# A change to a kernel

A Trainium2 kernel in raw Bass. Each change is traced through the code before it is run; then its result is given, and at the end why.

## The inputs

From the reference program:

~~~python
D_MODEL = 1024
BATCH = 1
SEQ = 512
DEPTH = 2
GRID_W = 64
CTX_LEN = 256
N_MIXERS = 2
RMS_EPS = 1e-6
RW_HEAD = 64
RW_WIDTH = D_MODEL
RW_HEADS = RW_WIDTH // RW_HEAD
W_LORA = 64
A_LORA = 64
RW_IN_COLS = 4 * RW_WIDTH + 2 * (W_LORA + A_LORA)
RW_MIX_COLS = 3 * RW_WIDTH + 2 * (W_LORA + A_LORA)
GN_EPS = 64e-5
DA_HEADS = 8
DA_HEAD = 64
DA_VHEAD = 2 * DA_HEAD
DA_QW = DA_HEADS * 2 * DA_HEAD
DA_VW = DA_HEADS * DA_VHEAD
DA_GW = DA_VW
DA_IN_COLS = 2 * DA_QW + DA_VW + DA_GW
SUBLN_EPS = 1e-5
ROPE_THETA = 10000.0
ROPE_FREQS = DA_HEAD // 4
Q_BLOCK = 128
N_A = (DEPTH + 1) // 2
N_B = DEPTH // 2
EPS = 1e-6
N_MOD = 9
GROUP_W = 256
MIX_W = 4 * GROUP_W
FNET_HEADS = 4
FNET_HD = GROUP_W // FNET_HEADS
MLA_HEADS = 4
QK_NOPE = 64
QK_ROPE = 32
AXIS_ROPE = QK_ROPE // 2
V_HD = 64
Q_RANK = 192
KV_RANK = 128
ROPE_BASE = 10000.0
SGU_HEADS = 4
SGU_HD = GROUP_W // SGU_HEADS
SGU_CHUNK = 128
POOL_WINDOWS = (2, 4, 8, 16)
POOL_GROUPS = len(POOL_WINDOWS)
D_FF = 2816
OFF_F = 0
def setup_inputs(seed=0):
    out = dict(first_inputs(seed))
    for name, value in second_inputs(seed + 1).items():
        if name != "x":
            out[name + "_2"] = value
    return out
def setup_inputs(seed=0):
    import zlib
    import numpy as np
    out = dict(_drawn_inputs(seed))
    spreads = {}
    factors = {'norm_g': 6.042,
     'rw_w2': 44.588,
     'rw_a0': 7.036,
     'rw_a2': 7.198,
     'rw_gn_g': 64.0,
     'rw_gn_b': 64.0,
     'da_qn': 42.377,
     'da_kn': 49.826,
     'da_lam': 8.0,
     'da_subln': 177.336,
     'ctx_2': 64.0,
     'c_ctx_2': 20.191,
     'g_ffn1_2': 21.368,
     'g_q_2': 200.0,
     'w_uq_2': 10.314,
     'g_kv_2': 200.0,
     'g_sgu_2': 29.208,
     'b_sgu_2': 200.0,
     's_pool_2': 22.52,
     'g_ffn2_2': 22.216,
     'rw_kk': 6.877,
     'b_ada_2': 8.0,
     'w13_ffn1_2': 4.157,
     'w2_ffn1_2': 4.194,
     'g_mix_2': 6.58,
     'w_in_2': 2.972,
     'w_fnet_2': 23.799,
     'w_ukv_2': 3.398,
     'w_sgu_2': 8.0,
     'w_pool_2': 8.0,
     'w_out_2': 2.939,
     'w13_ffn2_2': 4.161,
     'w2_ffn2_2': 4.17}
    for name, (base, spread) in spreads.items():
        noise = np.random.default_rng([zlib.crc32(name.encode()), seed]).standard_normal(out[name].shape)
        drawn = base * np.exp(spread * noise) if base else spread * noise
        out[name] = jnp.asarray(drawn.astype(out[name].dtype))
    for name, factor in factors.items():
        out[name] = (out[name] * factor).astype(out[name].dtype)
    return out
~~~

## The kernel

This version passes the check below. Parts that the changes do not touch are left out, as marked.

~~~python
import math
from contextlib import ExitStack
import concourse.bass as bass
import numpy as np
from concourse import mybir
from concourse.alu_op_type import AluOpType as ALU
F32 = mybir.dt.float32
F32R = mybir.dt.float32r
ACT = mybir.ActivationFunctionType
AX = mybir.AxisListType.X
P = 128
D = 1024
KT = D // P
LAT = 512
CTX = 256
T = LAT + CTX
NB = T // P
# ... lines 18 to 20 left out
PAIRS = 8
D_FF = 2816
DA_HEADS = 8
FT = D_FF // P
DEPTH = 2
# ... lines 26 to 31 left out
ORDER = (
# ... lines 33 to 59 left out
        up = (col // (2 * n) == row // (2 * n)) & (col % (2 * n) >= n) & (row % (2 * n) < n)
# ... lines 61 to 73 left out
        cos, sin = np.ones((P, LAT), np.float32), np.zeros((P, LAT), np.float32)
# ... lines 75 to 89 left out
    for name, L in (("dft_lat", LAT), ("dft_ctx", CTX)):
# ... lines 91 to 97 left out
        for c0, L in BOTH:
# ... lines 99 to 104 left out
    out, at = {}, 0
# ... lines 106 to 215 left out
        self.name, self.base, self.per = name, 1, 1
    def at(self, i, k):
        return self.per * i + (self.base + k)
# ... lines 219 to 221 left out
    def mark(self, ins, sig=None):
        sig = sig or self.own
        ins.then_inc(sig.h, 1)
        self.count[sig] = self.count.get(sig, 0) + 1
        return sig
    def __call__(self, ins, sig=None):
        sig = self.mark(ins, sig)
        self.eng.wait_ge(sig.h, sig.at(self.i, self.count[sig]))
    def end(self, before={}):
# ... lines 231 to 234 left out
    def __init__(self, K, C, at, buf, sum_banks, pair=False):
        self.K, self.C, self.at, self.buf, self.sum_banks, self.pair = K, C, at, [b[:, 0:C] for b in buf], sum_banks, pair
# ... lines 237 to 276 left out
        at = self.sum_at(p) + t[0]
# ... lines 278 to 288 left out
        mm, PS, ones = self.K.nc.tensor.matmul, self.K.PS, self.K.const("ones")[:, 0:1]
# ... lines 290 to 305 left out
                ins = self.K.nc.tensor.transpose(PS[:, self.at + t * P:self.at + t * P + P], self.rec[:, t:t + 1].broadcast_to([P, P]), self.K.const("ident"))
# ... lines 307 to 312 left out
class Kernel:
    def __init__(self, nc, stack, dram):
# ... lines 315 to 326 left out
        self.PS = stack.enter_context(nc.psum_tensor("banks", [P, 8 * PSUM_BANK], F32))
# ... lines 328 to 341 left out
        self.mixer_at = (self.nc.sbuf_base + 31) // 32 * 32
        self.HN = self.sb(scope, f"x_normed_{tag}", KT * T)
        self.ring = self.sb(scope, f"weight_ring_{tag}", 2 * FT * 256)
# ... lines 345 to 355 left out
            self.nc.tensor.matmul(self.PS[:, b * 512:b * 512 + 256], self.const("ident"), self.consts[:, 0:256], start=True, stop=True)
    def sig(self, name, per=1):
        s = self.signals[name]
        s.per = per
        return s
    def advance(self, turns, *sigs):
        for s in sigs:
            s.base += s.per * turns
# ... lines 364 to 367 left out
        at, n = self.const_at[name]
        return self.consts[:, at:at + n]
    def par(self, name):
        at, n = PARAM_AT[name]
# ... lines 372 to 375 left out
        out, at = [], 0
# ... lines 377 to 381 left out
    def opening(self):
        nc, PS = self.nc, self.PS
        X, HN = self.x3(self.X), self.x3(self.HN)
        TILES, HK = 4, KT // 2
        order = (0, 2, 1, 3)
# ... lines 387 to 389 left out
        tile_at = (4608, 8704, 12800, 20480)
# ... lines 391 to 395 left out
        sil = self.small[:, 128:128 + 32 * KT].rearrange("p (k n) -> p k n", n=32)
        rows = self.ring[:, 4352:4352 + 2 * P].rearrange("p (s n) -> p s n", n=P)
# ... lines 398 to 402 left out
        ident, ones, eps = self.const("ident"), self.const("ones"), self.const("eps")[:, 0:1]
        bank = lambda b, n=512: PS[:, b * 512:b * 512 + n]
        row_bank, rstd_bank = bank(6, P), 4
        turn_bank = lambda s: bank((3, 7)[s % 2], P)
        mm, tt = nc.tensor.matmul, nc.vector.tensor_tensor
# ... lines 408 to 411 left out
        w_ready = [sig(f"first_w_ready{n}", 16) for n in range(TILES)]
        silu_ready, zeroed = sig("silu_ready"), sig("silu_zeroed")
        rows_done, rows_copied, turned, added = sig("ada_row_done0", 4), sig("ada_row_copied0"), sig("ada_transposed0"), sig("ada_tile_out0")
# ... lines 415 to 422 left out
        w_hi, w_lo, of_keys = sig("rw_w_hi", 4), sig("rw_w_lo", 4), (slice(P, 2 * P), slice(0, P))
# ... lines 424 to 511 left out
                def take_rows(n):
                    act.wait_ge(rows_done.h, rows_done.at(n, 4))
                    if n >= 2:
                        act.wait_ge(turned.h, turned.at(n - 2, 1))
                    nc.scalar.copy(rows[:, n % 2], row_bank).then_inc(rows_copied.h, 1)
# ... lines 517 to 630 left out
    def linear(self, name, x, segs, gate, C_norm, norm_at, also):
        nc, PS, X = self.nc, self.PS, self.x3(self.X)
        C, G = segs[-1][0] + segs[-1][1], 4
# ... lines 634 to 639 left out
        src = self.dram[name]
        norm_buf = [self.arena[:, 20480 + T * n:20480 + T * n + T] for n in range(3)]
        norm = RowNorm(self, C_norm, norm_at, norm_buf, (0, 1))
        sig, mm = self.sig, nc.tensor.matmul
        w_ready, own = [sig("w_ready0", 16), sig("w_ready1", 16)], sig("dve_order")
        w_hi, w_lo, y_hi, y_lo = sig("w_hi_ready0"), sig("w_lo_ready0"), sig("x_hi_ready"), sig("x_lo_ready")
        tile_done, tile_out = sig("tile_done0"), sig("group_out0")
        bank = lambda m, c0, n: PS[:, 2 * (m % 4) * 512 + c0:2 * (m % 4) * 512 + c0 + n]
# ... lines 648 to 765 left out
    def ffn(self, layer, which, segs, m, gain, tag, following):
        nc, PS, X = self.nc, self.PS, self.x3(self.X)
        C = segs[-1][0] + segs[-1][1]
# ... lines 769 to 796 left out
        order, held = [], []
# ... lines 798 to 821 left out
            ("w_hi", RING * 512, F32R), ("w_lo", RING * 512, F32R), ("ffn_tiles", 3 * 384 + 2 * T, F32),
# ... lines 823 to 837 left out
        tt, stt, mm = nc.vector.tensor_tensor, nc.vector.scalar_tensor_tensor, nc.tensor.matmul
        bank = lambda b, n=H: PS[:, b * 512:b * 512 + n]
# ... lines 840 to 844 left out
        w_ready = [sig(f"w_ready{s}", 16) for s in range(2)]
# ... lines 846 to 1235 left out
    def rwkv(self):
        nc, PS = self.nc, self.PS
        blk, ident = self.const("head_ones"), self.const("ident")
# ... lines 1239 to 1262 left out
        with_own, without = (E2[:, 0, :, 1:65], E2[:, 1, :, 0:64]), (E2[:, 0, :, 0:64], E2[:, 1, :, 1:65])
# ... lines 1264 to 1267 left out
        MK = [t.rearrange("p (b h d w n) -> p b h d w n", b=3, h=2, d=2, w=2) for t in (MK0, MK1)]
# ... lines 1269 to 1279 left out
        bank = lambda b, n=512: PS[:, b * 512:b * 512 + n]
# ... lines 1281 to 1286 left out
        w_ready, lw_ready, pads, more_ready = [sig(n, 16) for n in ("pair_w_ready", "pair_w_ready_r", "pair_w_ready_v", "pair_w_ready_g")], sig("lora_w_ready", 16), sig("pads_zeroed"), sig("pair_params_ready")
# ... lines 1288 to 1294 left out
        am_done, am_masked = sig("am_done", 24), sig("am_masked", 6)
# ... lines 1296 to 1311 left out
        ada_ready, ada_rest = [sig(f"ada_w_ready{s}", 16) for s in range(4)], sig("ada_w_rest", 16)
        rows_done, rows_copied, turned, cols_taken = sig("ada_row_done0", 4), sig("ada_row_copied0"), sig("ada_transposed0"), sig("ada_columns_taken")
        ada_added, back = sig("ada_tile_out0"), sig("residual_loaded", 64)
        w_hi, w_lo, y_stashed, y_back = sig("rw_w_hi", 4), sig("rw_w_lo", 4), sig("y_stashed", 16), sig("y_back", 16)
        ADA = 8
        HK = KT // 2
# ... lines 1318 to 1321 left out
        ada_w = lambda n, kt: ada_at[n % 4][:, kt] if n % 4 != 2 or kt < HK else ada_late[:, kt - HK]
        sil = self.small[:, 128:128 + 32 * KT].rearrange("p (k n) -> p k n", n=32)
        rows = spare[:, 0:2 * P].rearrange("p (s n) -> p s n", n=P)
# ... lines 1325 to 1329 left out
        mm, tt, stt = nc.tensor.matmul, nc.vector.tensor_tensor, nc.vector.scalar_tensor_tensor
# ... lines 1331 to 1335 left out
        with nc.Block() as block:
            @block.sync
            def _(sp):
# ... lines 1339 to 1350 left out
                last, early = PAIRS - 1, slice(0, 3)
# ... lines 1352 to 1379 left out
            def _(pool):
# ... lines 1381 to 1384 left out
                for i in range(PAIRS):
                    for j in range(3):
                        for e in range(2):
                            raw = MK[e][:, j].rearrange("p h d w n -> p h (d w n)")
# ... lines 1389 to 1395 left out
            def _(pe):
# ... lines 1397 to 1429 left out
                def broadcast(b, stat, done):
                    for n in range(NB):
                        for h in range(2):
                            ins = mm(PS[half(h), b * 512 + n * P:b * 512 + n * P + P], stat[:, 2 * n + h:2 * n + h + 1].broadcast_to([P, HD]),
                                     ident, start=True, stop=True)
# ... lines 1435 to 1526 left out
                def first_products(i, e, j):
                    for q in range(4):
                        d, src, ba, col = q % 2, (kb, bb)[q // 2], 4 * e + 2 * (q // 2), 128 * (q % 2)
# ... lines 1530 to 1674 left out
                def scan_of(i, fill):
# ... lines 1676 to 1678 left out
                    for n, (s, d) in enumerate(steps):
                        if n >= 2:
                            pe.wait_ge(state_ready.h, state_ready.at(i, n - 1))
                        to, before = ORDER[d][s], ORDER[d][s - 1]
# ... lines 1683 to 1689 left out
                    for c in range(NCH):
                        ds_ = [d for d in range(2) if ORDER[d][0] != c]
                        for d in ds_:
                            before = ORDER[d][ORDER[d].index(c) - 1]
# ... lines 1694 to 1721 left out
            def _(act):
                def take_rows(n):
                    act.wait_ge(rows_done.h, rows_done.at(n, 4))
                    if n >= 2:
                        act.wait_ge(turned.h, turned.at(n - 2, 1))
                    nc.scalar.copy(rows[:, n % 2], bank(6, P)).then_inc(rows_copied.h, 1)
                def take_columns(n):
                    act.wait_ge(turned.h, turned.at(n, 1))
                    nc.scalar.copy(mods[:, 4 * n:4 * n + 4], bank(7, P).rearrange("p (j c) -> p j c", c=32)[:, :, 0:2]).then_inc(cols_taken.h, 1)
# ... lines 1731 to 1776 left out
                def blocks_of(i):
# ... lines 1778 to 1800 left out
                    def take_hats(e, b, n, bnk, m):
                        src, dst = banks2(bnk) if n == 2 else bank(bnk).unsqueeze(1), kbb[e][:, b:b + n]
# ... lines 1803 to 1842 left out
            def _(dve):
# ... lines 1844 to 1970 left out
                def blocks_of(i, L):
                    heads = lambda m: m.unsqueeze(1).broadcast_to([P, 2, *m.shape[1:]])
                    for j in range(3):
                        for e in range(2):
                            dve.wait_ge(am_done.h, am_done.at(i, 4 * (2 * j + e) + 4))
                            src = banks2(4 * e + 2)
# ... lines 1977 to 2032 left out
                dve.wait_ge(cols_taken.h, cols_taken.at(ADA - 1, 1))
# ... lines 2034 to 2046 left out
    def diff_attention(self, gain, shift, scale_by):
        nc, PS = self.nc, self.PS
        HN = self.x3(self.HN)
        blk, ones, ident, eps = (self.const(n) for n in ("head_ones", "ones", "ident", "eps"))
# ... lines 2051 to 2053 left out
        QT, HEADS, QK_N = LAT // P, DA_HEADS, LAT + T
        Yf, rope, QKf, raw, sq, VGf, Pf, attn, AT, O, On, junk, lams, ada_w, rows = self.carve(
            self.arena, [8 * LAT, 2 * LAT, 2 * QK_N, QK_N, QK_N, 2 * 1280, 4 * T, 2 * T, 2 * T, LAT, LAT, P, 392, 4096, 2 * P])
        Y = Yf.rearrange("p (k n) -> p k n", n=LAT)
        cos, sin = rope[:, 0:LAT], rope[:, LAT:2 * LAT]
        part = lambda t: (t[:, 0:LAT], t[:, LAT:QK_N])
        QK = [part(QKf[:, s * QK_N:s * QK_N + QK_N]) for s in range(2)]
        raw, sq = part(raw), part(sq)
# ... lines 2062 to 2066 left out
        AT = AT.rearrange("p (s t n) -> p s t n", s=2, n=P)
        O, On = (t.rearrange("p (q n) -> p q n", n=P) for t in (O, On))
        W = self.ring[:, 0:4096].rearrange("p (k n) -> p k n", n=512)
        at_ring, landing = KT * T, 44672
# ... lines 2071 to 2083 left out
        bank = lambda b, n=512: PS[:, b * 512:b * 512 + n]
        ada_w = ada_w.rearrange("p (k n) -> p k n", n=512)
        W_free = [self.ring[:, 4096 * s:4096 * s + 4096].rearrange("p (k n) -> p k n", n=512) for s in range(2)]
        rows = rows.rearrange("p (s n) -> p s n", n=P)
# ... lines 2088 to 2094 stand in the diff
        gain_ready, hat_ready, hn_ready = sig("da_gain_ready"), sig("da_hat_ready"), sig("da_normed_ready")
        lam_loaded, lam_sums, lam_exps, lam_row, lam_bc = sig("lam_loaded", 32), sig("lam_sums"), sig("lam_exps"), sig("lam_row"), sig("lam_broadcast")
        lam_ready = sig("lam_ready")
        w_ready = [sig(f"da_w_ready{n}", 16) for n in range(3)]
        x_hi, w_hi, w_lo = sig("da_x_hi"), sig("da_w_hi", 4), sig("da_w_lo", 4)
        x_lo = [sig("da_x_lo"), sig("da_x_lo_odd")]
        k_done, q_done, vg_done = sig("k_projected"), sig("q_projected"), sig("vg_projected", NB)
        k_copied, q_copied, vg_copied, gate_ready = sig("k_taken"), sig("q_taken"), sig("vg_taken", NB), sig("da_gate_ready")
        stat_done, std_ready, rec_ready, bc_done = sig("qk_sums_done"), sig("qk_std_ready"), sig("qk_rstd_ready"), sig("qk_rstd_broadcast")
        k_wide = sig("k_rstd_wide")
        k_normed, rot_done, roped = sig("qk_normed"), sig("qk_rotated", 2), sig("qk_roped", 2)
        s_done, max_ready, p_ready, attn_ready = sig("scores_done", 2 * QT), sig("max_ready", QT), sig("probs_ready", 2 * QT), sig("attn_ready", QT)
        pt_done, at_ready, pv_done, pv_taken = sig("attn_transposed", QT), sig("attn_t_ready", QT), sig("pv_done", QT), sig("pv_taken", QT)
        ostd_ready, on_ready, ot_done, head_done = sig("out_std_ready"), sig("out_normed"), sig("out_transposed"), sig("head_done")
        silu_ready, sil_zeroed, ada_added = sig("silu_ready"), sig("silu_zeroed"), sig("ada_tile_out0")
        ada_ready, rows_done, rows_copied = sig("ada_w_ready0", 16), sig("ada_row_done0", 4), sig("ada_row_copied0")
# ... lines 2111 to 2121 stand in the diff
            @block.sync
            def _(sp):
                def head_weights(i, n):
                    if i < HEADS:
                        done, count = ((k_done, 1), (q_done, 1), (vg_done, NB))[n]
                        cols = (COLS[0], COLS[1], slice(2 * P, 4 * P))[n]
                        sp.wait_ge(done.h, done.at(i - 1, count))
# ... lines 2129 to 2138 stand in the diff
                ada_weights(0)
                sp.wait_ge(hat_ready.h, hat_ready.at(0, KT))
                sp.dma_start(self.x3(self.X)[:, :, LAT:T], self.dram["ctx2_t"]).then_inc(context_loaded.h, 16)
                ada_weights(1)
                head_weights(1, 0)
                head_weights(1, 1)
# ... lines 2145 to 2159 stand in the diff
            @block.tensor
            def _(pe):
                def triple(o, wh, wl, xh, xl, kt):
                    mm(o, wh, xh, start=kt == 0, stop=False)
                    mm(o, wh, xl, start=False, stop=False)
                    return mm(o, wl, xh, start=False, stop=kt == KT - 1)
                def first_projections():
                    for step in range(KT + 3):
                        if step < KT:
                            if step == 0:
                                pe.wait_ge(w_lo.h, w_lo.at(0, 1))
# ... lines 2171 to 2176 left out
                        if 0 <= step - 2 < KT:
                            if step == 2:
                                pe.wait_ge(w_lo.h, w_lo.at(0, 2))
# ... lines 2180 to 2183 left out
                        if step >= 3:
                            if step == 3:
                                pe.wait_ge(w_lo.h, w_lo.at(0, 3))
                            ins = triple(bank(1, CTX), WH[:, step - 3, COLS[2]], WL[:, step - 3, COLS[2]], XH[step - 3][:, LAT:T], XL[:, step - 3, LAT:T], step - 3)
                            if step - 3 == KT - 1:
                                ins.then_inc(vg_done.h, 1)
                            yield 0.36
                    pe.wait_ge(w_lo.h, w_lo.at(0, 4))
                    pe.wait_ge(k_copied.h, k_copied.at(0, 1))
                    for n in range(1, 3):
                        if n == 2:
                            pe.wait_ge(vg_copied.h, vg_copied.at(0, 1))
# ... lines 2196 to 2201 left out
                def tokens(n):
                    for kt in range(KT):
                        t = slice((n - 1) * P, n * P)
                        ins = triple(bank(6 + n % 2, 256), XH[kt][:, t], XL[:, kt, t], WH[:, kt, 2 * P:4 * P], WL[:, kt, 2 * P:4 * P], kt)
                        if kt == KT - 1:
                            ins.then_inc(vg_done.h, 1)
                        yield 0.36
                def values_turned():
                    for t in range(2):
                        ins = nc.tensor.transpose(bank(7)[:, t * P:t * P + P], turned_v[:, t * P:t * P + P], ident)
                    ins.then_inc(vg_done.h, 1)
                def first_rest():
                    for n in range(3, NB - 1):
                        pe.wait_ge(vg_copied.h, vg_copied.at(0, n - 1))
# ... lines 2216 to 2218 left out
                def projections(i):
# ... lines 2220 to 2227 left out
                    pe.wait_ge(w_lo.h, w_lo.at(i, 2))
# ... lines 2229 to 2236 left out
                    pe.wait_ge(w_lo.h, w_lo.at(i, 3))
                    for n in range(NB):
                        if n == 1:
                            pe.wait_ge(w_lo.h, w_lo.at(i, 4))
                            pe.wait_ge(std_ready.h, std_ready.at(i, 1))
                        if n >= 2:
                            pe.wait_ge(vg_copied.h, vg_copied.at(i, n - 1))
                        if n == 0:
                            for kt in range(KT):
                                ins = triple(bank(6, CTX), WH[:, kt, COLS[2]], WL[:, kt, COLS[2]], XH[kt][:, LAT:T], XL[:, kt, LAT:T], kt)
                                if kt == KT - 1:
                                    ins.then_inc(vg_done.h, 1)
# ... lines 2249 to 2258 left out
                def rotate(i, j, b):
                    if j:
                        pe.wait_ge(k_normed.h, k_normed.at(i, 1))
                    else:
                        pe.wait_ge(q_copied.h, q_copied.at(i, 1))
                    mm(bank(b), rot, QK[i % 2][j][:, 0:LAT], start=True, stop=True).then_inc(rot_done.h, 1)
                def scores(i, q):
                    if q:
                        pe.wait_ge(p_ready.h, p_ready.at(i, 2 * q))
                    else:
                        pe.wait_ge(roped.h, roped.at(i, 2))
                    for c0, n in BOTH:
                        for c in range(2):
                            ins = mm(bank(2 * c, T)[:, c0:c0 + n], QK[i % 2][0][half(c), q * P:q * P + P], QK[i % 2][1][half(c), c0:c0 + n],
# ... lines 2273 to 2275 left out
                def transposes(i, q):
                    pe.wait_ge(attn_ready.h, attn_ready.at(i, q + 1))
                    if q:
                        pe.wait_ge(pv_taken.h, pv_taken.at(i, q))
# ... lines 2280 to 2286 stand in the diff
                def values(i, q):
# ... lines 2288 to 2310 stand in the diff
                        ins = nc.tensor.transpose(bank(4)[:, q * P:q * P + P], On[:, q], ident)
                    ins.then_inc(ot_done.h, 1)
                def pull(fill, us):
                    while us > 0:
                        us -= next(fill, 99)
                self.keep_awake(0, 4)
                fill = first_projections()
                pull(fill, 8.4)
                pe.wait_ge(silu_ready.h, silu_ready.at(0, 1))
                ada_rows(0)
                pull(fill, 8.2)
                pe.wait_ge(lam_row.h, lam_row.at(0, 1))
                mm(bank(2, 1), ones[0:1, :], lrow[:, 5:6], start=True, stop=True).then_inc(lam_bc.h, 1)
                ada_turn(0)
# ... lines 2325 to 2343 stand in the diff
                    scores(i, 0)
                    pull(fill, 5.5)
                    if i:
                        out_transposes(i - 1)
                    pull(fill, 2.7)
                    scores(i, 1)
                    transposes(i, 0)
                    pull(fill, 5.5)
                    values(i, 0)
# ... lines 2353 to 2363 stand in the diff
                    pull(fill, 2.8)
                    transposes(i, 3)
                    if not last:
                        rotate(i + 1, 0, 1)
                        rotate(i + 1, 1, 0)
                    pull(fill, 99)
                    values(i, 3)
                pe.wait_ge(pv_taken.h, pv_taken.at(HEADS - 1, QT))
                ada_turn(ADA - 1)
                out_transposes(HEADS - 1)
            @block.scalar
            def _(act):
                def take_rows(n):
# ... lines 2377 to 2386 stand in the diff
                    nc.scalar.copy(raw[1], bank(6, T)).then_inc(k_copied.h, 1)
                def take_q(i):
                    act.wait_ge(q_done.h, q_done.at(i, 1))
                    nc.scalar.activation(sq[0], bank(6 if i else 0), ACT.Square)
                    nc.scalar.activation(QK[i % 2][0], bank(6 if i else 0), ACT.Copy, scale=self.par("da_qn")).then_inc(q_copied.h, 1)
# ... lines 2392 to 2394 left out
                def widen(i):
                    act.wait_ge(rec_ready.h, rec_ready.at(i, 1))
                    nc.scalar.copy(sq[1].rearrange("p (c n) -> p c n", n=HD), rec[:, 8:20].unsqueeze(2).broadcast_to([P, 2 * NB, HD])).then_inc(k_wide.h, 1)
                def take_vg(i, n):
                    act.wait_ge(vg_done.h, vg_done.at(i, n + 1))
# ... lines 2400 to 2402 left out
                    nc.scalar.copy(dst, bank(6 + n % 2 if i or n else 1, 256)).then_inc(vg_copied.h, 1)
                def head(i, n):
                    act.wait_ge(w_ready[min(n, 2)].h, w_ready[min(n, 2)].at(i, 16))
                    nc.scalar.copy(WH[:, :, COLS[n]], W[:, :, COLS[n]]).then_inc(w_hi.h, 1)
                def gate(i):
                    act.wait_ge(vg_copied.h, vg_copied.at(i, QT + 1))
# ... lines 2409 to 2419 left out
                def take_attn(i, q):
                    act.wait_ge(pt_done.h, pt_done.at(i, q + 1))
                    if q >= 2:
                        act.wait_ge(pv_done.h, pv_done.at(i, q - 1))
# ... lines 2424 to 2437 stand in the diff
                def out_deviations(i):
                    act.wait_ge(pv_taken.h, pv_taken.at(i, QT))
# ... lines 2440 to 2444 left out
                for k in range(KT):
                    act.wait_ge(hat_ready.h, hat_ready.at(0, k + 1))
                    for c, (c0, n) in enumerate(BOTH):
                        dst = HN[:, k, c0:c0 + n] if k % 2 else XH[k][:, c0:c0 + n]
# ... lines 2449 to 2461 left out
                take_columns(0)
# ... lines 2463 to 2468 left out
                take_rows(1)
# ... lines 2470 to 2481 stand in the diff
                    exps(i, 0)
                    if i:
                        take_out(i - 1)
                    if not last:
# ... lines 2486 to 2490 left out
                    if not last:
# ... lines 2492 to 2495 left out
                    if not last:
                        deviations(i + 1)
                    if i + 2 < HEADS:
                        head(i + 2, 0)
# ... lines 2500 to 2506 stand in the diff
                    exps(i, 3)
# ... lines 2508 to 2516 stand in the diff
                        take_vg(i + 1, 5)
                    take_values(i, 3)
                    out_deviations(i)
                    if not last:
                        gate(i + 1)
                take_columns(ADA - 1)
                take_out(HEADS - 1)
            @block.gpsimd
            def _(pool):
                for k in range(1, KT, 2):
                    pool.wait_ge(x_hi.h, x_hi.at(0, k + 1))
                    nc.gpsimd.tensor_tensor(XL[:, k], HN[:, k], XH[k].bitcast(F32), ALU.subtract).then_inc(x_lo[1].h, 1)
            @block.vector
            def _(dve):
                def remainder(i, n):
                    dve.wait_ge(w_hi.h, w_hi.at(i, n + 1))
                    tt(WL[:, :, COLS[n]], W[:, :, COLS[n]], WH[:, :, COLS[n]].bitcast(F32), ALU.subtract).then_inc(w_lo.h, 1)
                def hat(k):
                    for c, (c0, n) in enumerate(BOTH):
                        ins = stt(HN[:, k, c0:c0 + n], X[:, k, c0:c0 + n], A[:, k, c:c + 1], rstd[:, c0:c0 + n], ALU.mult, ALU.mult)
                    ins.then_inc(hat_ready.h, 1)
                def reciprocals(i, L):
# ... lines 2539 to 2554 stand in the diff
                    both = PS[:, 0:2048].rearrange("p (c n) -> p c n", c=2)[:, :, 0:T]
# ... lines 2556 to 2577 left out
                nc.vector.memset(sil, 0.0).then_inc(sil_zeroed.h, 1)
                dve.wait_ge(sil_zeroed.h, sil_zeroed.at(0, 1))
                nc.vector.tensor_copy(sil[:, :, 0:2], self.par("silu_in")[:, 16:32].rearrange("p (k c) -> p k c", c=2)).then_inc(silu_ready.h, 1)
# ... lines 2581 to 2601 left out
                L(nc.vector.tensor_scalar(lrow[:, 5:6], lrow[:, 4:5], lam_init, -1.0, ALU.add, ALU.mult), lam_row)
                dve.wait_ge(lam_bc.h, lam_bc.at(0, 1))
# ... lines 2604 to 2611 stand in the diff
                    for q in range(QT):
                        maxima(i, q, L)
                        if q == 0 and i:
                            finish(i - 1, L)
                        if q == 1 and not last:
                            remainder(i + 1, 3)
                        combine(i, q, L)
                        if q == 0 and not last:
                            remainder(i + 1, 2)
                        if q == 2 and not last:
                            reciprocals(i + 1, L)
                        if q == 2 and i + 2 < HEADS:
# ... lines 2624 to 2630 stand in the diff
                self.advance(L.count[own], own)
        self.advance(1, lam_loaded, lam_sums, lam_exps, lam_row, lam_bc, lam_ready)
# ... lines 2633 to 2642 stand in the diff
    def mix_buffers(self, tag):
        arena_n, held = 24 * T + NB * 256 + NB * 512, 1024 + 256 + 1024 + 2560
        x, arena, ring, w = 0, 2 * KT * T, 2 * KT * T + arena_n, 2 * KT * T + arena_n + held
        keys_at = arena + 16 * T
        self.HH, self.HL, self.arena, self.ring, self.WH, self.WL, self.WH2, self.WL2, self.late, self.ZH, self.ZL = self.place(tag, [
            ("n_hi", KT * T, F32R, x), ("n_lo", KT * T, F32R, x + KT * T), ("arena", arena_n, F32, arena), ("weight_ring", held, F32, ring),
            ("w_hi", 2 * KT * P, F32R, w), ("w_lo", 2 * KT * P, F32R, w + 2 * KT * P),
# ... lines 2650 to 2674 left out
    def mixing(self, layer, last, gain, shift, scale, gate, following):
        nc, PS = self.nc, self.PS
        segs = LATENT if last else BOTH
        C = segs[-1][0] + segs[-1][1]
        nb, S = C // P, len(segs)
        X, HH, HL = self.x3(self.X), self.x3(self.HH), self.x3(self.HL)
        ones, ident, blk, eps, rot = (self.const(n) for n in ("ones", "ident", "head_ones", "eps", "rot_mla"))
# ... lines 2682 to 2701 left out
        cos, sin = rope[:, 0:LAT], rope[:, LAT:2 * LAT]
# ... lines 2703 to 2722 left out
        bank = lambda b, n=512: PS[:, b * 512:b * 512 + n]
        half = lambda c: slice(HD * c, HD * c + HD)
        qs = lambda qt: slice(qt * P, qt * P + P)
        mm, tt, stt = nc.tensor.matmul, nc.vector.tensor_tensor, nc.vector.scalar_tensor_tensor
# ... lines 2727 to 2742 left out
        w_ready = [sig(f"w_ready{s}", 16) for s in range(2)]
# ... lines 2744 to 2746 left out
        w_hi, w_lo, z_hi, z_lo = sig("w_hi_ready0"), sig("w_lo_ready0"), sig("g_hi_ready0"), sig("g_lo_ready")
# ... lines 2748 to 2765 left out
        with nc.Block() as block:
# ... lines 2767 to 2827 left out
            def _(pe):
# ... lines 2829 to 2919 left out
                def values(p):
                    hp, qt = pairs[p]
                    pe.wait_ge(at_a.h, at_a.at(0, p + 1))
                    pe.wait_ge(at_v.h, at_v.at(0, p + 1))
                    if p:
                        pe.wait_ge(o_out.h, o_out.at(0, p))
                    t0, t1 = keys(qt)
                    for t in range(t0, t1):
                        for c in range(2):
                            ins = mm(bank(4, P)[half(c)], Vt[:, t, half(2 * hp + c)], AT[:, c, t * P:t * P + P], start=t == t0, stop=t == t1 - 1)
                            if c == 0 and t == t1 - 1:
                                even = ins
                    return even, ins
# ... lines 2933 to 2995 left out
            def _(act):
# ... lines 2997 to 3052 left out
                def take_head(i):
                    b = 2 * (i % 3)
                    act.wait_ge(head_done.h, head_done.at(0, i + 1))
                    dst, src = (QH[0:96, i, 0:C], PS[0:96, b * 512:b * 512 + C]) if i < 4 else (KH[0:64, i - 4], PS[0:64, b * 512:b * 512 + T])
# ... lines 3057 to 3256 left out
def build(nc, dram):
    with ExitStack() as stack:
# ... lines 3259 to 3277 left out
        for layer in range(DEPTH):
            last = layer == DEPTH - 1
# ... lines 3280 to 3294 left out
def packed(i):
# ... lines 3296 to 3304 left out
    C = D
# ... lines 3306 to 3329 left out
    for src, dst in ((a["w_fnet_2"], fn), (a["w_pool_2"], pool)):
# ... lines 3331 to 3363 left out
def kernel(**inputs):
# ... lines 3365 to 3368 left out
    dram = {n: nc.dram_tensor(f"in_{n}", v.shape, F32, kind="ExternalInput").ap() for n, v in arrays.items()}
    dram["y_stash"] = nc.dram_tensor("y_stash", (P, 6 * T), F32, kind="Internal").ap()
    dram["out"] = nc.dram_tensor("out_t", (P, KT, LAT), F32, kind="ExternalOutput").ap()
# ... lines 3372 to 3375 left out
~~~

## The check

Each version is built for the chip and then run in the instruction-level simulator with its race detector on. The run must end, and the outputs must be finite and agree with the reference within bounds. A version can fail by a data race, a semaphore race, a deadlock, NaN or inf, wrong values, a read of memory that it has not written, or a refusal by the build. The simulator fills memory that was never written with NaN and refuses most reads of bytes that still belong to an earlier tile.

## Change 1, to the kernel above

~~~diff
--- before.py
+++ after.py
@@ -2088,7 +2088,7 @@
         sil = small[:, 128:128 + 32 * KT].rearrange("p (k n) -> p k n", n=32)
         mods2 = self.mods[:, 96:384].rearrange("p (t c) -> p t c", c=2)
         ada_bank = bank(5)[:, 384:512]
-        EARLY, ADA = 4, 36
+        EARLY, ADA = 2, 36
         half = lambda c: slice(HD * c, HD * c + HD)
         mm, tt, stt = nc.tensor.matmul, nc.vector.tensor_tensor, nc.vector.scalar_tensor_tensor
         sig = self.sig
@@ -2111,11 +2111,20 @@
         turned, cols_taken = sig("ada_transposed0"), sig("ada_columns_taken")
         context_loaded = sig("context_loaded", 16)
         own = sig("dve_order")
+        extra = {1: ADA - 5, 2: ADA - 3}
+        tile_at = lambda i, q: EARLY + QT * i + q if i < HEADS - 1 else (ADA - 6, ADA - 4, ADA - 2, ADA - 1)[q]
+        tile_before = lambda i, q: tile_at(i, q - 1) if q else tile_at(i - 1, QT - 1)
+        WH_free = nc.alloc_sbuf_tensor_at("da_w_free", [P, 4096], F32, offset=self.mixer_at + 4 * (at_ring + 4096))[:, :].rearrange("p (k n) -> p k n", n=512)
         def ada_home(n):
-            if n in (ADA - 3, ADA - 2):
-                s = n - (ADA - 3)
-                return W_free[s], w_ready[s], w_ready[s].at(HEADS, 16)
-            return ada_w, ada_ready, ada_ready.at(n if n < ADA - 3 else n - 2, 16)
+            if n == ADA - 5:
+                return W_free[0], w_ready[0], w_ready[0].at(HEADS, 16)
+            if n == ADA - 4:
+                return W_free[1], w_ready[1], w_ready[1].at(HEADS, 16)
+            if n == ADA - 3:
+                return WH_free, w_ready[2], w_ready[2].at(HEADS, 16)
+            if n == ADA - 1:
+                return W_free[0], w_ready[0], w_ready[0].at(HEADS + 1, 16)
+            return ada_w, ada_ready, ada_ready.at(n if n < ADA - 2 else ADA - 5, 16)
         X, A, rstd = self.x3(self.X), small[:, 52:68].rearrange("p (k c) -> p k c", c=2), bank(2, T)
         at, n_rope = self.phase_at["rope_da"]
         with nc.Block() as block:
@@ -2129,10 +2138,10 @@
                         sp.dma_start(W[:, :, cols], self.dram["da_head"][i][:, :, cols]).then_inc(w_ready[n].h, 16)
                 def ada_weights(n):
                     to, loaded, _ = ada_home(n)
-                    if n in (ADA - 3, ADA - 2):
+                    if n in (ADA - 5, ADA - 4, ADA - 3):
                         sp.wait_ge(vg_done.h, vg_done.at(HEADS - 1, NB))
                     elif n:
-                        sp.wait_ge(rows_done.h, rows_done.at(n - 1 if n < ADA - 1 else n - 3, 4))
+                        sp.wait_ge(rows_done.h, rows_done.at(n - 1 if n < ADA - 2 else n - 4, 4))
                     sp.dma_start(to, self.dram[f"ada2_w{n // 18}"][n % 18]).then_inc(loaded.h, 16)
                 sp.dma_start(lamv, self.dram["da_lam"]).then_inc(lam_loaded.h, 16)
                 sp.dma_start(rope, self.dram["tables"][:, at:at + n_rope]).then_inc(lam_loaded.h, 16)
@@ -2145,15 +2154,16 @@
                 for n in range(2, EARLY):
                     ada_weights(n)
                 head_weights(1, 2)
-                for i in range(HEADS):
+                for i in range(HEADS - 1):
                     for q in range(QT):
-                        ada_weights(EARLY + QT * i + q)
+                        ada_weights(tile_at(i, q))
                         if q == 1:
                             head_weights(i + 2, 0)
                             head_weights(i + 2, 1)
                         elif q == 3:
                             head_weights(i + 2, 2)
-                sp.wait_ge(vg_done.h, vg_done.at(HEADS - 1, NB))
+                for n in (ADA - 5, ADA - 4, ADA - 6, ADA - 3, ADA - 2, ADA - 1):
+                    ada_weights(n)
                 for n in range(2):
                     self.prefetch(sp, n, self.dram["da_out"][n].rearrange("p k n -> p (k n)"))
                 sp.wait_ge(context_loaded.h, context_loaded.at(0, 16))
@@ -2280,7 +2290,7 @@
                     elif i:
                         pe.wait_ge(head_done.h, head_done.at(i - 1, 1))
                     if i or q:
-                        ada_turn(EARLY + QT * i + q - 1)
+                        ada_turn(tile_before(i, q))
                     for t in range(NB):
                         ins = nc.tensor.transpose(bank(4, T)[:, t * P:t * P + P], attn[:, q % 2, t * P:t * P + P], ident)
                     ins.then_inc(pt_done.h, 1)
@@ -2288,23 +2298,23 @@
                     pe.wait_ge(at_ready.h, at_ready.at(i, q + 1))
                     if q == 0:
                         pe.wait_ge(vg_copied.h, vg_copied.at(i, NB))
-                    ada_rows(EARLY + QT * i + q)
+                    ada_rows(tile_at(i, q), tile_before(i, q) if i or q else EARLY - 1)
                     for t in range(NB):
                         ins = mm(bank(5)[:, 256:256 + P], AT[:, q % 2, t], V(i, t), start=t == 0, stop=t == NB - 1)
                     ins.then_inc(pv_done.h, 1)
-                def ada_rows(n):
+                def ada_rows(n, before=None, to=ada_bank):
                     w, loaded, count = ada_home(n)
                     pe.wait_ge(loaded.h, count)
-                    if n:
-                        pe.wait_ge(cols_taken.h, cols_taken.at(n - 1, 1))
+                    if before is not None:
+                        pe.wait_ge(cols_taken.h, cols_taken.at(before, 1))
                     for kt in range(KT):
                         for g in range(4):
-                            ins = mm(ada_bank[32 * g:32 * g + 32, :], sil[:, kt, :], w[:, kt, g * P:g * P + P], start=kt == 0, stop=kt == KT - 1)
+                            ins = mm(to[32 * g:32 * g + 32, :], sil[:, kt, :], w[:, kt, g * P:g * P + P], start=kt == 0, stop=kt == KT - 1)
                             if kt == KT - 1:
                                 ins.then_inc(rows_done.h, 1)
-                def ada_turn(n):
+                def ada_turn(n, to=ada_bank):
                     pe.wait_ge(rows_copied.h, rows_copied.at(n, 1))
-                    nc.tensor.transpose(ada_bank, rows[:, n % 2], ident).then_inc(turned.h, 1)
+                    nc.tensor.transpose(to, rows[:, n % 2], ident).then_inc(turned.h, 1)
                 def out_transposes(i):
                     pe.wait_ge(on_ready.h, on_ready.at(i, 1))
                     for q in range(QT):
@@ -2325,19 +2335,15 @@
                 pull(fill, 99)
                 stats(0)
                 fill = first_rest()
-                ada_rows(1)
+                pe.wait_ge(vg_copied.h, vg_copied.at(0, 1))
+                rotate(0, 0, 1)
+                ada_rows(1, 0)
                 pe.wait_ge(lam_ready.h, lam_ready.at(0, 1))
                 key_roots(0)
                 ada_turn(1)
                 pull(fill, 2.8)
-                rotate(0, 0, 1)
                 rotate(0, 1, 4)
-                ada_rows(2)
-                pull(fill, 2.8)
-                ada_turn(2)
-                ada_rows(3)
                 pull(fill, 99)
-                ada_turn(3)
                 for i in range(HEADS):
                     last = i == HEADS - 1
                     fill = iter(()) if last else projections(i + 1)
@@ -2353,11 +2359,20 @@
                     scores(i, 2)
                     transposes(i, 1)
                     pull(fill, 5)
+                    if last:
+                        ada_rows(extra[1], to=bank(6, P))
                     values(i, 1)
                     scores(i, 3)
+                    if last:
+                        ada_turn(extra[1], bank(7, P))
                     transposes(i, 2)
                     pull(fill, 5.7)
+                    if last:
+                        ada_rows(extra[2], to=bank(6, P))
                     values(i, 2)
+                    if last:
+                        pe.wait_ge(cols_taken.h, cols_taken.at(extra[1], 1))
+                        ada_turn(extra[2], bank(7, P))
                     if not last:
                         pe.wait_ge(p_ready.h, p_ready.at(i, 2 * QT))
                         key_roots(i + 1)
@@ -2377,10 +2392,11 @@
                     act.wait_ge(rows_done.h, rows_done.at(n, 4))
                     if n >= 2:
                         act.wait_ge(turned.h, turned.at(n - 2, 1))
-                    nc.scalar.copy(rows[:, n % 2], ada_bank).then_inc(rows_copied.h, 1)
+                    nc.scalar.copy(rows[:, n % 2], bank(6, P) if n in extra.values() else ada_bank).then_inc(rows_copied.h, 1)
                 def take_columns(n):
                     act.wait_ge(turned.h, turned.at(n, 1))
-                    nc.scalar.copy(mods2[:, 4 * n:4 * n + 4], ada_bank.rearrange("p (j c) -> p j c", c=32)[:, :, 0:2]).then_inc(cols_taken.h, 1)
+                    src = bank(7, P) if n in extra.values() else ada_bank
+                    nc.scalar.copy(mods2[:, 4 * n:4 * n + 4], src.rearrange("p (j c) -> p j c", c=32)[:, :, 0:2]).then_inc(cols_taken.h, 1)
                 def take_k(i):
                     act.wait_ge(k_done.h, k_done.at(i, 1))
                     nc.scalar.activation(sq[1], bank(6, T), ACT.Square)
@@ -2424,14 +2440,14 @@
                     elif i:
                         act.wait_ge(pv_done.h, pv_done.at(i - 1, q + 3))
                     if i or q:
-                        take_columns(EARLY + QT * i + q - 1)
+                        take_columns(tile_before(i, q))
                     nc.scalar.copy(AT[:, q % 2].rearrange("p t n -> p (t n)"), bank(4, T)).then_inc(at_ready.h, 1)
                 def take_values(i, q):
                     act.wait_ge(pv_done.h, pv_done.at(i, q + 1))
                     act.wait_ge(attn_ready.h, attn_ready.at(i, q + 1))
                     if i and q == 0:
                         act.wait_ge(on_ready.h, on_ready.at(i - 1, 1))
-                    take_rows(EARLY + QT * i + q)
+                    take_rows(tile_at(i, q))
                     r0 = stat[:, i % 2, q, 4:5]
                     nc.scalar.activation(O[:, q], bank(5)[:, 256:256 + P], ACT.Copy, scale=r0)
                     nc.scalar.activation(junk, bank(5)[:, 256:256 + P], ACT.Square, scale=r0, accum_out=ssq[:, q:q + 1]).then_inc(pv_taken.h, 1)
@@ -2470,12 +2486,8 @@
                 head(1, 1)
                 take_columns(1)
                 take_vg(0, 3)
-                take_rows(2)
                 take_vg(0, 4)
-                take_columns(2)
-                take_rows(3)
                 take_vg(0, 5)
-                take_columns(3)
                 gate(0)
                 for i in range(HEADS):
                     last = i == HEADS - 1
@@ -2500,7 +2512,11 @@
                         head(i + 2, 1)
                     if not last:
                         take_vg(i + 1, 0)
+                    if last:
+                        take_rows(extra[1])
                     take_values(i, 1)
+                    if last:
+                        take_columns(extra[1])
                     take_attn(i, 2)
                     if not last:
                         widen(i + 1)
@@ -2508,9 +2524,13 @@
                     if not last:
                         take_vg(i + 1, 1)
                         take_vg(i + 1, 2)
+                    else:
+                        take_rows(extra[2])
                     take_values(i, 2)
                     if not last:
                         take_vg(i + 1, 3)
+                    else:
+                        take_columns(extra[2])
                     take_attn(i, 3)
                     if not last:
                         take_vg(i + 1, 4)
@@ -2539,16 +2559,16 @@
                     dve.wait_ge(std_ready.h, std_ready.at(i, 1))
                     L(nc.vector.reciprocal(rec, std), rec_ready)
                     L(nc.vector.tensor_scalar_mul(q_scale[i % 2], rec[:, 0:8], scale))
-                def norm_and_rope(i, L):
+                def turn_by(i, j, b, L):
+                    x = QK[i % 2][j][:, 0:LAT]
+                    dve.wait_ge(rot_done.h, rot_done.at(i, j + 1))
+                    L.mark(tt(raw[j][:, 0:LAT], bank(b), sin, ALU.mult))
+                    L(tt(x, x, cos, ALU.mult))
+                    L(tt(x, x, raw[j][:, 0:LAT], ALU.add), roped)
+                def normed_key(i, L):
                     dve.wait_ge(bc_done.h, bc_done.at(i, 1))
                     dve.wait_ge(k_copied.h, k_copied.at(i, 1))
                     L(stt(QK[i % 2][1], raw[1], self.par("da_kn"), bank(2, T), ALU.mult, ALU.mult), k_normed)
-                    for j, b in enumerate((1, 4 if i == 0 else 0)):
-                        x = QK[i % 2][j][:, 0:LAT]
-                        dve.wait_ge(rot_done.h, rot_done.at(i, j + 1))
-                        L.mark(tt(raw[j][:, 0:LAT], bank(b), sin, ALU.mult))
-                        L(tt(x, x, cos, ALU.mult))
-                        L(tt(x, x, raw[j][:, 0:LAT], ALU.add), roped)
                 def maxima(i, q, L):
                     dve.wait_ge(s_done.h, s_done.at(i, 2 * q + 2))
                     st = stat[:, i % 2, q]
@@ -2604,8 +2624,10 @@
                 L(nc.vector.tensor_copy(neg_lam, bank(2, 1)))
                 L(nc.vector.tensor_scalar_mul(subln, self.par("da_subln"), 1.0 - lam_init), lam_ready)
                 reciprocals(0, L)
+                turn_by(0, 0, 1, L)
+                normed_key(0, L)
                 remainder(1, 0)
-                norm_and_rope(0, L)
+                turn_by(0, 1, 4, L)
                 remainder(1, 1)
                 for i in range(HEADS):
                     last = i == HEADS - 1
@@ -2624,7 +2646,9 @@
                             remainder(i + 2, 0)
                             remainder(i + 2, 1)
                     if not last:
-                        norm_and_rope(i + 1, L)
+                        normed_key(i + 1, L)
+                        turn_by(i + 1, 0, 1, L)
+                        turn_by(i + 1, 1, 0, L)
                 finish(HEADS - 1, L)
                 dve.wait_ge(cols_taken.h, cols_taken.at(ADA - 1, 1))
                 L(tt(mods2, mods2, self.par("b_ada_2").unsqueeze(2).broadcast_to([P, 4 * ADA, 2]), ALU.add), ada_added)
@@ -2633,10 +2657,11 @@
         self.advance(1, silu_ready, sil_zeroed, ada_added, context_loaded, gain_ready)
         self.advance(KT, hat_ready, x_hi)
         self.advance(KT // 2, hn_ready, *x_lo)
-        self.advance(ADA - 2, ada_ready)
+        self.advance(ADA - 4, ada_ready)
         self.advance(ADA, rows_done, rows_copied, turned, cols_taken)
-        self.advance(HEADS + 1, *w_ready[:2])
-        self.advance(HEADS, w_ready[2], w_hi, w_lo)
+        self.advance(HEADS + 2, w_ready[0])
+        self.advance(HEADS + 1, *w_ready[1:])
+        self.advance(HEADS, w_hi, w_lo)
         self.advance(HEADS, k_done, q_done, vg_done, k_copied, q_copied, vg_copied, gate_ready, stat_done, std_ready, rec_ready,
                      bc_done, k_wide, k_normed, rot_done, roped, s_done, max_ready, p_ready, attn_ready, pt_done, at_ready, pv_done,
                      pv_taken, ostd_ready, on_ready, ot_done, head_done)
~~~

### Trace

1. Hunks in order.
 - EARLY 4→2.
 - `extra`, `tile_at`, `tile_before`, `WH_free` (new SBUF view) and `ada_home` are new; they use `ada_w`, `W_free`, `w_ready[0..2]`, `ada_ready`.
 - `ada_weights`: waits on `vg_done` and `rows_done`.
 - SP: loop over HEADS-1, then six tiles; the separate `vg_done` wait goes.
 - PE `transposes`/`values`/`ada_rows`/`ada_turn`: tile indices, optional target bank and wait.
 - PE preamble: `rotate(0,0,1)` earlier; tiles 2 and 3 leave.
 - PE loop: extra tiles in the last head on banks 6 and 7.
 - ACT: `take_rows`/`take_columns` source banks, indices, preamble removals, last-head insertions.
 - DVE: `norm_and_rope` split into `turn_by` and `normed_key`.
 - Advances for `ada_ready` and `w_ready`.

2. Tile order. For i<7, `tile_at` gives 2+4i+q, so 2..29. For i=7 it gives 30, 32, 34, 35, and extra adds 31 and 33.
 - PE rows: `values(7,0)` 30; `ada_rows(extra[1])` 31; `values(7,1)` 32; `ada_rows(extra[2])` 33; `values(7,2)` 34; `values(7,3)` 35. This is monotone, so `rows_done.at(n, 4)` fits.
 - Turns: 29 in `transposes(7,0)`, 30, then 31 after `scores(7,3)`, 32, then 33, 34, 35.
 - ACT rows: 30, 31, 32, 33, 34, 35; columns: 30, 31, 32, 33, 34, 35.
 All four counters run in tile order.

3. Does the last head form a wait cycle? ACT `take_rows(31)` needs `turned` 29 and `rows_done` 31; PE issues both before `values(7,1)`. `take_columns(31)` needs `ada_turn(31)`, which follows `scores(7,3)`; that waits `p_ready.at(7,6)`, the exps of q=2. The line placing `exps(i,2)` is left out, but the visible sequence puts `exps(i,3)` after `take_attn(i,2)`, and the old order already put q=2 work before it. `transposes(7,2)` needs `pv_taken.at(7,2)`, given by `take_values(7,1)`, ahead of `take_columns(31)`. `take_columns(33)` needs `ada_turn(33)`, whose `rows_copied` 33 came earlier on ACT. No cycle in the printed lines.

4. Banks 6 and 7 in the last head. Is an earlier reader still there? `values(7,0)` waits `vg_copied.at(i, NB)`, so all value projections of head 7 have been taken before `ada_rows(31, to=bank(6, P))`. Reuse by tile 33: PE waited `rows_copied` 31 in `ada_turn(31)`, so bank 6 has been read; for bank 7 the added `cols_taken.at(extra[1], 1)` wait precedes `ada_turn(33)`. The `rows` slots are kept by `turned.at(n - 2, 1)`. Closed.

5. DMA counts. `ada_ready` carries tiles 0..30 at indices 0..30 and tile 34 at ADA-5 = 31: 32 in all, which equals the advance of ADA-4. `w_ready[0]`: 8 head loads, then 31 at index 8 and 35 at index 9: 10 = HEADS+2. `w_ready[1]`: 8+1, `w_ready[2]`: 8+1. All agree. Buffer waits: tile 34 waits `rows_done` of 34-4=30, the last user of `ada_w`; tile 35 waits that of 31, the last user of `W_free[0]`. Both are right.

6. SP order at the tail is 31, 32, 30, 33, 34, 35. Can 31's wait on `vg_done.at(7, NB)` stall 30? That count comes from projections(7), drained by `pull(fill, 99)` in head 6 before `values(6,3)`; tile 29, needed by the latter, was already issued. No stall.

7. Where do the three end buffers lie? `W_free[s]` is `self.ring[:, 4096 * s:4096 * s + 4096]`, so `W_free[1]` is words 4096..8191 of the ring. `WH_free` is at `offset=self.mixer_at + 4 * (at_ring + 4096)`, with `at_ring` = KT * T = 6144. The allocations are `self.mixer_at = (...)//32*32`, then `self.HN` of KT * T = 6144 words, then `self.ring`. HN takes 24576 bytes, a multiple of 32, so the ring starts at mixer_at + 4*6144, that is at `at_ring`, as the name says. `WH_free` therefore starts 4096 words into the ring and is 4096 words long: exactly the bytes of `W_free[1]`. The body of `sb` is left out, yet consecutive allocation from the recorded base gives this.

8. Is the sharing ordered? Tile 32 (ADA-4) goes to `W_free[1]`, tile 33 (ADA-3) to `WH_free`. For n=33, `ada_weights` takes the branch `if n in (ADA - 5, ADA - 4, ADA - 3)` and waits only for `vg_done.at(HEADS - 1, NB)`, already met for 31. Between the two issues SP waits only for tile 30's `rows_done.at(29, 4)`, reached in `values(6,3)`. Tile 32 is read by PE in `values(7,1)`, a head later, after waiting `w_ready[1].at(8,16)`. Nothing makes SP wait for `w_ready[1]` or for `rows_done` of 32 before it issues 33.

9. Does the queue order the two DMAs? The Trainium skill's DMA page says two DMAs through one engine are not ordered in their writes and that the completion semaphore is the only ordering. So DMA 33 writes the same 4096 words per partition as DMA 32 with no order. It also overwrites them while PE may read tile 32 as `w[:, kt, g * P:g * P + P]`. If 33 lands first in full, tile 32's modulation columns come from tile 33's weights, so the values would be wrong as well.

10. Could the tensor name keep them apart? `WH_free` is another handle on a fixed offset, while `W_free` slices the ring; the bytes are the same physical SBUF. The build evidently allows explicit placements. With `WH_free` and `W_free` as written, the only thing removing the overlap would be a ring placed elsewhere, against lines `self.HN` and `self.ring`.

11. DVE and PE preamble. `rotate(0,0,1)` waits `q_copied` and, before it, `vg_copied.at(0, 1)`, so bank 1 is free of `take_vg(0,0)`. `turn_by(0,0,1)` waits `rot_done` 1; `normed_key` then waits `bc_done`, from `key_roots(0)` after `lam_ready`, signalled before both. `rotate(0,1,4)` waits `k_normed`. Counts of `rot_done` and `roped` stay 2 per head. The bank used by `key_roots` is left out, beyond `bank(2, T)` in the read. `ada_rows(1, 0)` keeps the wait on columns of tile 0. Nothing found.

12. Weighing: counters, banks 6 and 7 and the ordering cycle close. The buffer alias of steps 7 to 9 does not: tile 33's DMA into `WH_free` has no order with tile 32's DMA into `W_free[1]` nor with the PE reads of it. The lack of order holds on every schedule, so the race detector should report it before wrong values reach a comparison. Forecast: data race in SBUF.

Verdict before the run: it fails with a data race (chance of passing: 9 in 100).

### Result

The version failed with a data race.

~~~text
RaceCondition: Single-core race (core 0)
WRITE(da_w_free_16873) without proper synchronization with prior op WRITE(weight_ring_first) that updates da_w_ready1 to 145, but this WRITE only waited on da_w_ready1 >= 129. Both are SDMA packets (numbered per (queue, engine) ring, over the whole run, in the order their producers registered them): prior is packets on HWDGE queue of SP (qSPDynamicHW) engines 0,1,2,3,4,5,6,7,8,9,10,11,12,13,14,15 (#133 on engine 0); current is packets on HWDGE queue of SP (qSPDynamicHW) engines 0,1,2,3,4,5,6,7,8,9,10,11,12,13,14,15 (#135 on engine 0): same ring (engine 0), but no packet from #133 up to (not in [cut]
Prior Instruction I-16985 :  SP DMACopy wait:S[norm_rstd_broadcast]>=51 out=[dt.float32@weight_ring_first_set+4096:[[11264, 128], [1, 4096]]] in=[dt.float32@in_ada2_w1_set+7340032:[[4096, 128], [1, 4096]]] queue=qSPDynamicHW mode=Copy oob_is_err=True cce_op=AluOpType.bypass single_packet=False ant_dge_precooked=True  update:S[da_w_ready1]+=16
Current Instruction I-16989 :  SP DMACopy wait:S[norm_rstd_broadcast]>=51 out=[dt.float32@da_w_free_16873_set:[[4096, 128], [1, 4096]]] in=[dt.float32@in_ada2_w1_set+7864320:[[4096, 128], [1, 4096]]] queue=qSPDynamicHW mode=Copy oob_is_err=True cce_op=AluOpType.bypass single_packet=False ant_dge_precooked=True  update:S[am_done]+=16
~~~

## Trying a fix

Steps 7 to 9 found this. I-16985 (#133) is tile 32, raising `da_w_ready1` to 145; I-16989 (#135) is tile 33 through `da_w_free`, ordered only after 129. The cut message hides the rest. The three real buffers must rotate behind `rows_done`.

~~~diff
--- before.py
+++ after.py
@@ -2115,5 +2115,4 @@
         tile_at = lambda i, q: EARLY + QT * i + q if i < HEADS - 1 else (ADA - 6, ADA - 4, ADA - 2, ADA - 1)[q]
         tile_before = lambda i, q: tile_at(i, q - 1) if q else tile_at(i - 1, QT - 1)
-        WH_free = nc.alloc_sbuf_tensor_at("da_w_free", [P, 4096], F32, offset=self.mixer_at + 4 * (at_ring + 4096))[:, :].rearrange("p (k n) -> p k n", n=512)
         def ada_home(n):
             if n == ADA - 5:
@@ -2121,9 +2120,9 @@
             if n == ADA - 4:
                 return W_free[1], w_ready[1], w_ready[1].at(HEADS, 16)
-            if n == ADA - 3:
-                return WH_free, w_ready[2], w_ready[2].at(HEADS, 16)
+            if n == ADA - 2:
+                return W_free[0], w_ready[0], w_ready[0].at(HEADS + 1, 16)
             if n == ADA - 1:
-                return W_free[0], w_ready[0], w_ready[0].at(HEADS + 1, 16)
-            return ada_w, ada_ready, ada_ready.at(n if n < ADA - 2 else ADA - 5, 16)
+                return W_free[1], w_ready[1], w_ready[1].at(HEADS + 1, 16)
+            return ada_w, ada_ready, ada_ready.at(n if n < ADA - 3 else ADA - 5, 16)
         X, A, rstd = self.x3(self.X), small[:, 52:68].rearrange("p (k c) -> p k c", c=2), bank(2, T)
         at, n_rope = self.phase_at["rope_da"]
@@ -2139,8 +2138,8 @@
                 def ada_weights(n):
                     to, loaded, _ = ada_home(n)
-                    if n in (ADA - 5, ADA - 4, ADA - 3):
+                    if n in (ADA - 5, ADA - 4):
                         sp.wait_ge(vg_done.h, vg_done.at(HEADS - 1, NB))
                     elif n:
-                        sp.wait_ge(rows_done.h, rows_done.at(n - 1 if n < ADA - 2 else n - 4, 4))
+                        sp.wait_ge(rows_done.h, rows_done.at(n - 1 if n < ADA - 3 else n - 3, 4))
                     sp.dma_start(to, self.dram[f"ada2_w{n // 18}"][n % 18]).then_inc(loaded.h, 16)
                 sp.dma_start(lamv, self.dram["da_lam"]).then_inc(lam_loaded.h, 16)
@@ -2660,7 +2659,6 @@
         self.advance(ADA - 4, ada_ready)
         self.advance(ADA, rows_done, rows_copied, turned, cols_taken)
-        self.advance(HEADS + 2, w_ready[0])
-        self.advance(HEADS + 1, *w_ready[1:])
-        self.advance(HEADS, w_hi, w_lo)
+        self.advance(HEADS + 2, *w_ready[:2])
+        self.advance(HEADS, w_ready[2], w_hi, w_lo)
         self.advance(HEADS, k_done, q_done, vg_done, k_copied, q_copied, vg_copied, gate_ready, stat_done, std_ready, rec_ready,
                      bc_done, k_wide, k_normed, rot_done, roped, s_done, max_ready, p_ready, attn_ready, pt_done, at_ready, pv_done,
~~~

Tiles 33, 34 and 35 now reuse `ada_w`, `W_free[0]` and `W_free[1]` after `rows_done` of 30, 31 and 32, so PE has waited for each earlier load and finished reading it. Loads total 32 on `ada_ready`, 10 each on `w_ready[0]` and `w_ready[1]`, 8 on `w_ready[2]`, matching the advances. No awaited row needs a load queued behind its wait. The main risk is a hidden fault in the new preamble or in banks 6 and 7. Chance of passing: 82 in 100.

The patched version passed the check.

The run confirms that the rotation removes the race and that the new counts hold; the patched version was not run on a chip. The patch cures the fault. It gives up the fourth view, which was never a fourth buffer: the load of tile 33 waits for the rows of 30, where the change's own wait for it was only on `vg_done`, and the loads of 34 and 35 wait for the rows of 31 and 32, one tile later than in the change. "must rotate" is too strong: a wait for tile 32's rows before load 33 would also order the pair.

## Why change 1 failed

The deciding rule is from the Trainium skill's DMA page: two DMAs on one queue have no write order, only the completion semaphore orders them. Before the change, the two tiles loaded behind `vg_done` went to separate slices of the ring, and each reuse of `ada_w` waited for the rows of its last tile.

A chip can be harmed (not run): SP issues the load of tile 33 without waiting for PE to read tile 32 in `values(7,1)`. If both loads have landed by that read, one buffer serves two tiles and at least one tile's columns are wrong, whichever write lands last.

The trace in hindsight. The forecast was right, for the right cause. Steps 7 and 8 decided it: the address sum and the absent wait. Step 1 is false where it lists `ada_home` as new: the function stood before the change, which rewrote its body.

Step 9 is false where it says "If 33 lands first in full, tile 32's modulation columns come from tile 33's weights". If 33 lands first, 32 overwrites it, so tile 32 is right and tile 33 is computed from 32's weights; the stated outcome needs 33 to land last.

The counts in step 5 recount correctly for the failing version: 32, 10, 9 and 9. Step 7's consecutive placement rested on the left-out body of `sb`; the reported race settles that the two ranges overlap, but the printed message gives no address that would show them to be equal. Steps 3 and 11 rested partly on left-out `exps` and `key_roots` lines; the patched version, which keeps those parts, passed the check with them.

To carry over. When a change parks DMA loads in memory freed by finished work, reduce every explicit offset and ring slice to word ranges, and where two loads share words, check that the later one is issued only after a wait which shows that the earlier one has landed and that its readers are done.
